# Prologue rework: second block's RMS statistics taken from token rows through a DRAM round trip, with first loads and engine order rearranged

A Trainium2 kernel in raw Bass, reviewed for correctness before it was run.

## The reference

~~~python
import jax, jax.numpy as jnp
from jax import lax
import numpy as np
D_MODEL = 1024
BATCH = 1
SEQ = 4096
DEPTH = 1
DEC_BATCH = 1
DEC_SEQ = 32
PAST_LEN = 4096
CHUNK = 64
D_MIX = D_MODEL
D_A = D_MIX // 2
D_B = D_MIX - D_A
CONV_A = 3
CONV_B = 31
RMS_EPS = 1e-6
LN_EPS = 1e-5
D_IN = 4 * D_A + 3 * D_B
SPLITS = [D_A, 2 * D_A, 3 * D_A, 4 * D_A, 4 * D_A + D_B, 4 * D_A + 2 * D_B]
kernel_name = "hybrid_shortconv_conformerconv_stream_step"
def rms_norm(x, g):
    x32 = x.astype(jnp.float32)
    y = x32 * lax.rsqrt(jnp.mean(x32 * x32, axis=-1, keepdims=True) + RMS_EPS)
    return (y * g.astype(jnp.float32)).astype(x.dtype)
def layer_norm(x, g, b):
    x32 = x.astype(jnp.float32)
    mu = jnp.mean(x32, axis=-1, keepdims=True)
    xc = x32 - mu
    var = jnp.mean(xc * xc, axis=-1, keepdims=True)
    y = xc * lax.rsqrt(var + LN_EPS) * g.astype(jnp.float32) + b.astype(jnp.float32)
    return y.astype(x.dtype)
def causal_dwconv(hist, u, w):
    k1 = w.shape[0] - 1
    xp = jnp.concatenate([hist.astype(u.dtype), u], axis=1)
    y = lax.conv_general_dilated(
        xp, w[:, None, :].astype(u.dtype), window_strides=(1,), padding='VALID',
        dimension_numbers=('NWC', 'WIO', 'NWC'), feature_group_count=u.shape[-1])
    return y, xp[:, xp.shape[1] - k1:, :]
def mixer_layer(x, hist_a, hist_b, norm_g, w_in, conv_a_w, conv_b_w, conv_b_bias,
                ln_b_g, ln_b_b, w_out):
    hn = rms_norm(x, norm_g)
    proj = jnp.einsum('btd,de->bte', hn, w_in.astype(hn.dtype))
    h_a, b_a, c_a, z_a, a_b, g_b, z_b = jnp.split(proj, SPLITS, axis=-1)
    conv_a, new_a = causal_dwconv(hist_a, c_a * h_a, conv_a_w)
    out_a = b_a * conv_a * jax.nn.silu(z_a)
    v_b = a_b * jax.nn.sigmoid(g_b)
    conv_b, new_b = causal_dwconv(hist_b, v_b, conv_b_w)
    s_b = jax.nn.silu(layer_norm(conv_b + conv_b_bias.astype(conv_b.dtype), ln_b_g, ln_b_b))
    out_b = s_b * jax.nn.silu(z_b)
    mixed = jnp.concatenate([out_a, out_b], axis=-1)
    y = jnp.einsum('bte,ed->btd', mixed, w_out.astype(mixed.dtype))
    return x + y, new_a, new_b
def setup_inputs(seed: int = 0) -> dict:
    key = jax.random.key(seed)
    ks = jax.random.split(key, 14)
    f32 = jnp.float32
    return {
        "x_prompt": jax.random.normal(ks[0], (BATCH, SEQ, D_MODEL), f32),
        "x_sample": jax.random.normal(ks[1], (DEC_BATCH, DEC_SEQ, D_MODEL), f32),
        "state_conv_a": jax.random.normal(ks[2], (DEPTH, DEC_BATCH, CONV_A - 1, D_A), f32),
        "state_conv_b": 0.5 * jax.random.normal(ks[3], (DEPTH, DEC_BATCH, CONV_B - 1, D_B), f32),
        "norm_g": 1.0 + 0.02 * jax.random.normal(ks[4], (DEPTH, D_MODEL), f32),
        "w_in": jax.random.normal(ks[5], (DEPTH, D_MODEL, D_IN), f32) * D_MODEL ** -0.5,
        "conv_a_w": jax.random.normal(ks[6], (DEPTH, CONV_A, D_A), f32) * CONV_A ** -0.5,
        "conv_b_w": jax.random.normal(ks[7], (DEPTH, CONV_B, D_B), f32) * CONV_B ** -0.5,
        "conv_b_bias": 0.02 * jax.random.normal(ks[8], (DEPTH, D_B), f32),
        "ln_b_g": 1.0 + 0.02 * jax.random.normal(ks[9], (DEPTH, D_B), f32),
        "ln_b_b": 0.02 * jax.random.normal(ks[10], (DEPTH, D_B), f32),
        "w_out": jax.random.normal(ks[11], (DEPTH, D_MIX, D_MODEL), f32) * D_MIX ** -0.5,
        "final_norm_g": 1.0 + 0.02 * jax.random.normal(ks[12], (D_MODEL,), f32),
    }
def reference(x_prompt, x_sample, state_conv_a, state_conv_b, norm_g, w_in, conv_a_w,
              conv_b_w, conv_b_bias, ln_b_g, ln_b_b, w_out, final_norm_g):
    hp, hs = x_prompt, x_sample
    bp = x_prompt.shape[0]
    pa_list, pb_list, sa_list, sb_list = [], [], [], []
    for l in range(DEPTH):
        zero_a = jnp.zeros((bp, CONV_A - 1, D_A), hp.dtype)
        zero_b = jnp.zeros((bp, CONV_B - 1, D_B), hp.dtype)
        hp, pa, pb = mixer_layer(hp, zero_a, zero_b, norm_g[l], w_in[l], conv_a_w[l],
                                 conv_b_w[l], conv_b_bias[l], ln_b_g[l], ln_b_b[l], w_out[l])
        hs, sa, sb = mixer_layer(hs, state_conv_a[l], state_conv_b[l], norm_g[l], w_in[l],
                                 conv_a_w[l], conv_b_w[l], conv_b_bias[l], ln_b_g[l],
                                 ln_b_b[l], w_out[l])
        pa_list.append(pa); pb_list.append(pb); sa_list.append(sa); sb_list.append(sb)
    y_prompt = rms_norm(hp, final_norm_g)
    y_sample = rms_norm(hs, final_norm_g)
    new_conv_a_prompt = jnp.stack(pa_list, axis=0)
    new_conv_b_prompt = jnp.stack(pb_list, axis=0)
    new_conv_a_sample = jnp.stack(sa_list, axis=0)
    new_conv_b_sample = jnp.stack(sb_list, axis=0)
    return (y_prompt, y_sample, new_conv_a_prompt, new_conv_b_prompt, new_conv_a_sample, new_conv_b_sample)
_drawn_inputs = setup_inputs
def setup_inputs(seed=0):
    import zlib
    import numpy as np
    out = dict(_drawn_inputs(seed))
    spreads = {}
    factors = {'conv_b_bias': 6.37, 'ln_b_g': 8.0, 'ln_b_b': 8.0, 'final_norm_g': 2.888}
    for name, (base, spread) in spreads.items():
        noise = np.random.default_rng([zlib.crc32(name.encode()), seed]).standard_normal(out[name].shape)
        drawn = base * np.exp(spread * noise) if base else spread * noise
        out[name] = __import__('jax').numpy.asarray(drawn.astype(out[name].dtype))
    for name, factor in factors.items():
        out[name] = (out[name] * factor).astype(out[name].dtype)
    return out
~~~

## The kernel before

This version passed the check below.

Parts that the change does not touch are left out, as marked.

~~~python
import concourse.bass as bass
from concourse import mybir
from contextlib import ExitStack
F32 = mybir.dt.float32
F32R = mybir.dt.float32r
I32 = mybir.dt.int32
ALU = mybir.AluOpType
ACT = mybir.ActivationFunctionType
P = 128
D = 1024
KC = D // P
DA = 512
JT = DA // P
SEQ, SAMPLE = 4096, 32
KA, KB = 3, 31
HA, HB = KA - 1, KB - 1
RMS_EPS, LN_EPS = 1e-6, 1e-5
RMS_SCALE = D ** -0.5
BLOCKS = 9
TB = 460
PAD = BLOCKS * TB - SEQ - SAMPLE
S0, P0 = PAD, PAD + SAMPLE
TOK = BLOCKS * TB
STAT_COLS = 4
STAT_ROWS = TB // STAT_COLS
HALF = KC // 2
HC = HALF * P
SECTION = {"h": 0, "b": 1, "c": 2, "z": 3, "a": 4, "g": 5, "zb": 6}
ORDER = [("ga", 0), ("zz", 0), ("hc", 0), ("ga", 1), ("bz", 0), ("hc", 1), ("bz", 1),
# ... lines 30 to 32 left out
UNITS = 5
PERIODS = UNITS * G14
II, III = G14, 4 * G14
PRODUCTS = 7 * (III - II)
# ... lines 37 to 44 left out
FIRST_TILES = [(n, t) for b in range(2) for n in range(2) for t in (2 * b, 2 * b + 1)]
TILE_AT = {nt: c + 1 for c, nt in enumerate(FIRST_TILES + [(n, t) for n in range(2, G14) for t in range(4)])}
# ... lines 47 to 52 left out
CHUNK_OF = [0, 4, 5, 1, 6, 7, 3]
P1, P5, P6, P2, P7, P3, P4 = range(7)
QA, QB, QD, QC = 0, 1, 2, 3
QUARTER = {"A": QA, "B": QB, "D": QD, "C": QC}
TILE_QUARTER = "ADBC"
# ... lines 58 to 82 left out
ACT_AT, DVE_AT, POOL_AT = numbered(act_ops), numbered(dve_ops), numbered(pool_ops)
# ... lines 84 to 92 left out
JOBS = UNITS * JT
ACC_W = [SAMPLE + HB + 2 * TB - P0, 2 * TB, 2 * TB, 2 * TB, TB]
CA_W = [SAMPLE + HA + 2 * TB - P0, 2 * TB, 2 * TB, 2 * TB, TB]
VW, UW = 968, 928
VP, UP = HB + SAMPLE + HB, HA + SAMPLE + HA
# ... lines 98 to 125 left out
TAPS_BEFORE, TAPS_AFTER, JOB_END, TAPS_LEFT = tap_plan()
def conv_sent(job):
    return 32 * (job + 1) if job < JT else 32 * JT + 16 * (job + 1 - JT)
OB = 512
RT = OB // P
OBLOCKS = SEQ // OB
LN_OPS = 18
SAMPLE_ROWS = SEQ // P
RSQRT_SEED = 1597463007.0
ACC_BANK, STAT_BANK = 6, 7
FIRST_BANK = [7, 6]
HI_ORDER = [0, 1, 3, 2, 4, 5, 6]
def build_program(nc, A):
    ctx = ExitStack()
    with ctx:
        def sb(name, shape, dt=F32, scope=ctx):
            return scope.enter_context(nc.sbuf_tensor(name, shape, dt))
        def sb_two(name, shape, scope=ctx):
            with ExitStack() as short:
                split = sb(name, shape, F32R, short)
            return split, sb(f"{name}_f32", shape, F32, scope)
        def sem(name):
            return ctx.enter_context(nc.semaphore(name))
        conv_d = nc.dram_tensor("conv_spill", [DA, TOK], F32).ap()
        zb_d = nc.dram_tensor("zb_spill", [DA, TOK], F32).ap()
        outa_d = nc.dram_tensor("outa_spill", [DA, TOK], F32).ap()
        rstd_d = nc.dram_tensor("rstd_spill", [1, BLOCKS * P * STAT_COLS], F32).ap()
        forms_d = nc.dram_tensor("weight_forms", [G14, P, 8 * 2 * HC], F32).ap()
# ... lines 154 to 200 left out
        hrow = sb("h_rows", [P, 2, D])
        raw = sb("x_rows_again", [P, 2, D])
        cb = [cb0, cb1]
        MIX = [mix1, mix2]
        MIX_F32 = [mix1_f32, mix2_f32]
        ps = ctx.enter_context(nc.psum_tensor("ps", [P, 8, 512], F32))
        acc_ps = ps[:, ACC_BANK:ACC_BANK + 2, :].rearrange("p b t -> p (b t)")
        xf_flat = xf[:, :, :, :].rearrange("p s k t -> p (s k t)")
        xf_flat_f32 = xf_f32[:, :, :, :].rearrange("p s k t -> p (s k t)")
        first_squares = [xf_f32[:, 6, :, :],
                         ring_f32[:, 4:8, :, :].rearrange("p c l m -> p (c l m)")[:, 0:2 * HALF * TB]
                         .rearrange("p (k t) -> p k t", t=TB)]
        def first_stats(b):
            return ps[0:STAT_ROWS, FIRST_BANK[b], 0:STAT_COLS]
        def chunks(g, a, b, f32=False):
            if g % 2:
                return (ring_f32 if f32 else ring)[:, a:b, :, :]
            flat = xf_flat_f32 if f32 else xf_flat
            return flat[:, 2 * HC * a:2 * HC * b].rearrange("p (c l m) -> p c l m", c=b - a, l=2)
        def raw_weights(g, f):
            if g == 1:
                return ring_f32[:, 8, :, :] if f == 0 else row[:, :].rearrange("p (c m) -> p c m", c=2)
            at = (8 + f) * 2 * HC
# ... lines 224 to 226 left out
        def wait_chunks_free(eng, g):
            if g >= 2:
                eng.wait_ge(tile_done, TILE_AT[g - 2, 3])
                eng.wait_ge(forms_out[0][g % 2], 32 * (g // 2))
                eng.wait_ge(forms_out[1][g % 2], 16 * (g // 2))
        def standing_x(b, part, a, e):
            return xf[:, 3 + 2 * b + part, a:e, :]
        def bank_of(n, t):
# ... lines 235 to 255 left out
        def late_after(p):
            return next((r for r in range(p + 1, 4 * G14) if late_slot(r) == late_slot(p)), None)
        def late_split(n, part):
            g = n - III
            if g < 0:
# ... lines 261 to 263 left out
            return (range(4 * g + 4, 4 * g + 6), [4 * g + 6], [4 * g + 7])[part]
        const_in = sem("const_in")
        gain_in = sem("norm_g_in")
        ready0 = sem("pool_consts_ready")
        mean_w_ready = sem("mean_weights_ready")
        first_sq = sem("first_blocks_squared")
        first_sum = sem("first_squares_summed")
        first_stat = sem("first_mean_squares")
        first_spread = sem("first_rstd_spread")
        x01_scaled = sem("x01_scaled")
        x01_hi = sem("x01_hi")
        x01_lo = sem("x01_lo")
        first_x_in = [sem(f"first_x_in_{x}") for x in range(4)]
        st_in = [[sem(f"x_raw_in_{x}_{h}") for h in range(2)] for x in range(4)]
        rows_in = sem("x_row_in")
        row_sq = sem("x_row_squared")
        x_ms = sem("x_mean_square_eps")
        x_rstd = sem("x_rstd")
        rstd_out = sem("x_rstd_out")
        x_spread = sem("x_rstd_spread")
        x_gain = sem("x_times_gain")
        x_scaled = sem("x_scaled")
# ... lines 286 to 482 left out
        def _(sp):
            chan = lambda t: t.rearrange("(j p) k -> p j k", p=P)
            consts = [(wb[:, :, :], chan(A["conv_b_w"])), (wa[:, :, :], chan(A["conv_a_w"])),
                      (hist_b[:, :, :], chan(A["state_conv_b"])), (hist_a[:, :, :], chan(A["state_conv_a"])),
                      (bias_b[:, :], A["conv_b_bias"]),
                      (ln_g[:, :], A["ln_b_g"]), (ln_b[:, :], A["ln_b_b"])]
            def prompt_rows(b):
                at = BLK0 + TB * (b - 1)
                return A["x_prompt"][at:at + TB, :].rearrange("(r c) d -> r c d", c=STAT_COLS)
            def load_row(w, r):
# ... lines 493 to 496 left out
                src = prompt_rows(2 * w + r // STAT_COLS)[:, r % STAT_COLS, :]
                sp.dma_start(row[0:STAT_ROWS, :], src).then_inc(rows_in, 16)
            def load_st(w, x, h):
                if w == 1:
# ... lines 501 to 504 left out
                k = slice(2 * h, 2 * h + 2)
                sp.dma_start(st[:, x, k, :], src[:, k]).then_inc(st_in[x][h], 16)
            def send_rstd(w, b):
                sp.wait_ge(x_rstd, stat_count(w, b) + 2)
                at = P * STAT_COLS * (2 * w + b)
                dst = rstd_d[0, at:at + TB].rearrange("(r c) -> r c", c=STAT_COLS)
                sp.dma_start(dst, x_rs[0:STAT_ROWS, STAT_COLS * b:STAT_COLS * (b + 1)]).then_inc(rstd_out, 16)
            def spread_rstd(w, b):
                sp.wait_ge(rstd_out, 16 * stat_count(w, b))
                need(sp, x_scaled, 8 * (stat_count(w, b) - 1))
                at = P * STAT_COLS * (2 * w + b)
                sp.dma_start(spread[:, 0:TB], rstd_d[:, at:at + TB].to_broadcast([P, TB])).then_inc(x_spread, 16)
            def prepare_x(n, early):
                w, g = unit(n) + 1, n % G14
                if w > 4:
                    return
                if early:
                    if 1 <= g <= 4 * blocks_of(w):
                        if w == 1:
# ... lines 524 to 529 left out
                elif g == 5 or (g == 9 and w < 4):
                    send_rstd(w, (g - 5) // 4)
            def load_w(g):
                if g >= 2:
                    done = 1 if g == 2 else g
# ... lines 535 to 539 left out
            def store_forms(g):
                dst = forms_d[g].rearrange("p (c l m) -> p c l m", c=8, l=2)
                sp.wait_ge(w_lo_w, 2 * g + 2)
                for a, b in ((0, 2), (3, 4)):
                    sp.dma_start(dst[:, a:b], chunks(g, a, b).bitcast(F32)).then_inc(forms_out[0][g % 2], 16)
                sp.wait_ge(w_lo_s, 2 * g + 2)
                sp.dma_start(dst[:, 4:8], chunks(g, 4, 8).bitcast(F32)).then_inc(forms_out[1][g % 2], 16)
            def load_ring(g, c, slot):
                src = forms_d[g].rearrange("p (c l m) -> p c l m", c=8, l=2)
# ... lines 549 to 609 left out
            def load_wo(e):
# ... lines 611 to 613 left out
                sp.dma_start(wo_f32[:, e, 1, :], A["w_out"][P * e:P * (e + 1), :]).then_inc(wo_in[e % 2], 16)
            def load_first(dst, dram, L, j, arrived):
                src = dram[P * j:P * (j + 1), ln_cols(L):ln_cols(L) + OB]
                sp.dma_start(dst[:, j, :], src).then_inc(arrived, 16)
            def first_loads(g, half):
                j = 2 * (g % 2) + half
# ... lines 620 to 639 left out
                src = conv_d.rearrange("(j p) t -> p j t", p=P)[:, :, bass.ds(ln_cols(L), w)]
                sp.dma_start(cb[s][:, :, 0:w], src).then_inc(cb_in[s], 16)
            def load_mix(L, s):
                if not isinstance(L, int) or L >= 2:
                    sp.wait_ge(out_done, RT * (L - 1))
                w = ln_width(L)
                for at, dram, arrived in ((0, outa_d, oa_in), (JT, zb_d, zt_in)):
                    src = dram.rearrange("(j p) t -> p j t", p=P)[:, :, bass.ds(ln_cols(L), w)]
                    sp.dma_start(MIX_F32[s][:, 0, at:at + JT, 0:w], src).then_inc(arrived[s], 16)
            for x in range(2):
                src = A["xT"][0, :, x].rearrange("p (k t) -> p k t", t=TB)
                sp.dma_start(st[:, x, :, :], src).then_inc(first_x_in[x], 16)
            sp.dma_start(gain[:, :], A["norm_g"]).then_inc(gain_in, 16)
            for x in range(2, 4):
                src = A["xT"][1, :, x % 2].rearrange("p (k t) -> p k t", t=TB)
                sp.dma_start(st[:, x, :, :], src).then_inc(first_x_in[x], 16)
            load_w(0)
            load_w(1)
            for dst, src in consts:
                sp.dma_start(dst, src).then_inc(const_in, 16)
            load_w(2)
            store_forms(0)
            store_forms(1)
            for n in range(1, II):
                prepare_x(n, True)
                store_convs(n)
                spill(n - 1)
                prepare_x(n, False)
                if n + 2 < II:
                    load_w(n + 2)
# ... lines 670 to 737 left out
            sp.wait_ge(spill_dc[0], dc_sent(PERIODS - 2))
            sp.dma_start(fgain[:, :], A["final_norm_g"].to_broadcast([P, D])).then_inc(fg_in, 16)
            load_mix(1, 1)
            store_convs(PERIODS)
# ... lines 742 to 752 left out
        def _(pool):
            pool.memset(ones[:, :], 1.0).then_inc(ready0, 1)
            pool.memset(eps[:, :], RMS_EPS).then_inc(ready0, 1)
            pool.memset(ln_eps[:, :], LN_EPS).then_inc(ready0, 1)
            pool.memset(minus_half[:, :], -0.5).then_inc(ready0, 1)
            pool.memset(mean_w_f32[:, :], 1.0 / DA).then_inc(ready0, 1)
            pool.memset(ident[:, :], 0.0).then_inc(ready0, 1)
            pool.wait_ge(ready0, 6)
            pool.affine_select(out=ident[:, :], in_=ident[:, :], compare_op=ALU.not_equal, fill=1.0,
                               base=0, pattern=[[-1, P]], channel_multiplier=1).then_inc(ready0, 1)
            def row_rstd(r, rows, count):
                add = eps[0:rows, :]
                if rows < P:
                    pool.wait_ge(last_sq, 1)
                    add = mean_sq[0:rows, 1 - r:2 - r]
                    pool.tensor_tensor(add, ssq[0:rows, 1 - r:2 - r], eps[0:rows, :], ALU.add).then_inc(last_ms, 1)
                    pool.wait_ge(last_ms, 1)
                pool.wait_ge(h_sumsq, count)
                pool.tensor_tensor(mean_sq[0:rows, r:r + 1], ssq[0:rows, r:r + 1], add,
                                   ALU.add).then_inc(h_ms, 1)
                pool.wait_ge(h_ms, count)
                pool.tensor_tensor(rstd[0:rows, r:r + 1], mean_sq[0:rows, r:r + 1],
                                   minus_half[0:rows, :], ALU.pow).then_inc(h_rstd, 1)
            def x_row_rstd(b, count):
                cols = slice(STAT_COLS * b, STAT_COLS * (b + 1))
                pool.wait_ge(x_ms, count)
                need(pool, rstd_out, 16 * (count - 4))
                pool.tensor_tensor(x_rs[0:STAT_ROWS, cols], x_var[0:STAT_ROWS, cols],
                                   minus_half[0:STAT_ROWS, :].to_broadcast([STAT_ROWS, STAT_COLS]),
                                   ALU.pow).then_inc(x_rstd, 1)
            def x_mean_square(w, b):
                cols = slice(STAT_COLS * b, STAT_COLS * (b + 1))
                pool.wait_ge(row_sq, 8 * (w - 1) + STAT_COLS * (b + 1))
                pool.tensor_tensor(x_var[0:STAT_ROWS, cols], x_sq_sum[0:STAT_ROWS, cols],
                                   eps[0:STAT_ROWS, :].to_broadcast([STAT_ROWS, STAT_COLS]), ALU.add).then_inc(x_ms, 1)
            def x_scale(w, e):
                pool.wait_ge(x_gain, 16 * (w - 1) + e + 1)
                pool.wait_ge(x_spread, 16 * stat_count(w, e // KC))
                part = st[:, e // HALF, e % HALF, :]
                pool.tensor_tensor(part, part, spread[:, 0:TB], ALU.mult).then_inc(x_scaled, 1)
            def prepare_x(n):
                w, g = unit(n) + 1, n % G14
# ... lines 795 to 798 left out
                    x_mean_square(w, b)
                    x_row_rstd(b, stat_count(w, b) + 2)
                if g in (6, 7) or (g in (10, 11) and w < 4):
                    e = {6: 0, 7: 4, 10: 8, 11: 12}[g]
                    for x in range(e, e + 4):
                        x_scale(w, x)
            def weight_sums(g):
                wait_chunks_free(pool, g)
                if g == 1:
                    pool.wait_ge(first_stat, 2)
                for f in range(2):
                    pool.wait_ge(w_in[f][g % 2], 16 * (g // 2 + 1))
                low = lambda c: chunks(g, c, c + 1, True)[:, 0, 1, :]
                w11, w12, w21, w22 = [raw_chunk(g, c) for c in range(4)]
                pool.tensor_tensor(low(4), w21, w22, ALU.add).then_inc(w_sum, 1)
                pool.wait_ge(w_sum, 4 * g + 1)
                pool.tensor_tensor(low(5), low(4), w11, ALU.subtract).then_inc(w_sum, 1)
                pool.tensor_tensor(low(6), w11, w21, ALU.subtract).then_inc(w_sum, 1)
                pool.wait_ge(w_sum, 4 * g + 3)
# ... lines 818 to 831 left out
            def edges(n):
                uu, q = unit(n), which(n)
                job = JT * uu + q
                if kind(n) == "ga":
                    wait_v_free(pool, job)
                    to = v[:, job % 2, 0:HB]
                    if uu == 0:
                        pool.wait_ge(const_in, 112)
                        pool.tensor_copy(to, hist_b[:, q, :]).then_inc(pool_made, 1)
                        pool.memset(v[:, job % 2, HB + SAMPLE:VP], 0.0).then_inc(pool_made, 1)
                    else:
                        pool.wait_ge(pool_made, POOL_AT[period_of(kind(n), uu - 1, q), "carry"])
                        pool.tensor_copy(to, v_carry[:, q, :]).then_inc(pool_made, 1)
                if kind(n) == "hc":
                    wait_u_free(pool, n)
# ... lines 847 to 869 left out
            def carry(n):
# ... lines 871 to 874 left out
                if kind(n) == "ga":
                    at = VW - HB if uu == 0 else 2 * TB
                    pool.tensor_copy(v_carry[:, q, :], v[:, q % 2, at:at + HB]).then_inc(pool_made, 1)
                else:
                    at = UP + BLK0 + TB - HA if uu == 0 else 2 * TB
                    pool.tensor_copy(u_carry[:, q, :], u[:, at:at + HA]).then_inc(pool_made, 1)
            def last_quarter(n):
                s = n % 2
                pool.wait_ge(copied_d, n - II + 1)
                pool.wait_ge(copied_c, n - II + 1)
                pool.tensor_tensor(sets[:, s, QC, :], sets[:, s, QC, :], sets[:, s, QD, :],
                                   ALU.add).then_inc(c22_made, 1)
            def sums(L, s):
                w = ln_width(L)
# ... lines 889 to 891 left out
                pool.tensor_tensor(ta[:, :, 0:w], cb[s][:, 0:2, 0:w], cb[s][:, 2:4, 0:w],
                                   ALU.add).then_inc(ln_sum, 1)
                pool.wait_ge(ln_sum, 2 * L + 1)
                pool.tensor_tensor(ta[:, 0, 0:w], ta[:, 0, 0:w], ta[:, 1, 0:w], ALU.add).then_inc(ln_sum, 1)
            def sum_low(L):
                w = ln_width(L)
# ... lines 898 to 905 left out
            def column_rstd(L):
                pool.wait_ge(ln_cols_var, L + 1)
                pool.tensor_tensor(rstd_cols[:, :], var_cols[:, :], minus_half[:, :].to_broadcast([P, RT]),
                                   ALU.pow).then_inc(ln_cols_rstd, 1)
            def out_weight_low(e):
                pool.wait_ge(wo_hi, e + 1)
                pool.tensor_tensor(wo[:, e, 1, :], wo_f32[:, e, 1, :], wo[:, e, 0, :].bitcast(F32),
                                   ALU.subtract).then_inc(wo_lo, 1)
            x_row_rstd(0, 1)
            x_row_rstd(1, 2)
            pool.wait_ge(x01_lo, 4)
            weight_sums(0)
            pool.wait_ge(x01_lo, 8)
            sums_low(0)
            weight_sums(1)
            sums_low(1)
            for n in range(1, II):
                edges(n - 1)
                if n + 1 < II:
# ... lines 925 to 965 left out
                    row_rstd(rs, rows, R + 1)
                    if r == 0 and more(L, 1):
                        a_low(L + 1, 1 - s)
                    if r == 1 and more(L, 2):
                        sums(L + 2, s)
                        sum_low(L + 2)
            run_steps(pool, step)
        @block.scalar
        def _(act):
            def first_square(b, h):
                act.wait_ge(first_x_in[2 * b + h], 16)
                act.activation(first_squares[b][:, HALF * h:HALF * (h + 1), :], st[:, 2 * b + h, :, :], ACT.Square,
                               scale=RMS_SCALE).then_inc(first_sq, 1)
            def first_mean_square(b):
                act.wait_ge(first_stat, b + 1)
                act.activation(x_var[0:STAT_ROWS, STAT_COLS * b:STAT_COLS * (b + 1)], first_stats(b), ACT.Identity,
                               bias=eps[0:STAT_ROWS, :]).then_inc(x_ms, 1)
            def row_square(w, r):
                act.wait_ge(rows_in, 16 * (8 * (w - 1) + r + 1))
                act.wait_ge(x_ms, 2 * (w - 1) + r // STAT_COLS + 1)
                act.activation(row[0:STAT_ROWS, :], row[0:STAT_ROWS, :], ACT.Square, scale=RMS_SCALE,
                               accum_out=x_sq_sum[0:STAT_ROWS, r:r + 1]).then_inc(row_sq, 1)
            def times_gain(w, e):
                x = e // HALF
                k = e % KC
                act.wait_ge(st_in[x][e % HALF // 2], 16 * w)
                part = st[:, x, e % HALF, :]
                act.activation(part, part, ACT.Copy, scale=gain[:, k:k + 1]).then_inc(x_gain, 1)
            def squares_of_rows(n):
                w, g = unit(n) + 1, n % G14
# ... lines 996 to 1012 left out
            def late_high(r):
                slot = late_slot(r)
                act.wait_ge(ring_in[slot], late_weights_in(r))
                act.activation(ring[:, slot, 0, :], ring_f32[:, slot, 1, :], ACT.Copy).then_inc(late_hi, 1)
            def first_x_high(b, r):
                act.wait_ge(x01_scaled, KC * b + 2 * r + 2)
                act.activation(standing_x(b, 0, 2 * r, 2 * r + 2), st[:, 2 * b + r // 2, 2 * (r % 2):2 * (r % 2) + 2, :],
                               ACT.Copy).then_inc(x01_hi, 1)
# ... lines 1021 to 1035 left out
            FUNC = {"ga": ACT.Sigmoid, "zz": ACT.Silu, "hc": ACT.Copy, "bz": ACT.Silu}
# ... lines 1037 to 1072 left out
            def squares(L, s):
                w = ln_width(L)
                act.wait_ge(ln, ln_event(L, 1))
                act.activation(tb[:, :, 0:w], cb[s][:, 0:2, 0:w], ACT.Square).then_inc(ln_sq, 1)
                act.wait_ge(ln_mean, L + 1)
                act.activation(ta[:, :, 0:w], cb[s][:, 2:4, 0:w], ACT.Square).then_inc(ln_sq, 1)
            def sum_high(L):
                w = ln_width(L)
# ... lines 1081 to 1093 left out
                for j in range(JT):
                    act.activation(cb[s][:, j, 0:w], cb[s][:, j, 0:w], ACT.Silu, scale=ln_g[:, j:j + 1],
                                   bias=ln_b[:, j:j + 1]).then_inc(ln_silu, 1)
            def mixed_b_high(L, s):
                w = ln_width(L)
                act.wait_ge(ln, ln_event(L, 17))
                if isinstance(L, int) and L == 0:
                    act.wait_ge(half_done, 51)
                act.activation(high_of(L, s, JT), cb[s][:, :, 0:mix_width(L)], ACT.Copy).then_inc(b_hi, 1)
            first_square(0, 0)
            first_square(0, 1)
            first_square(1, 0)
            first_square(1, 1)
            act.wait_ge(ready0, 7)
            first_mean_square(0)
            weight_high(0, 0)
            weight_high(0, 1)
            first_x_high(0, 0)
            first_mean_square(1)
            first_x_high(0, 1)
            weight_high(1, 0)
            weight_high(1, 1)
            first_x_high(0, 2)
            first_x_high(0, 3)
            evacuate(0, 0)
            for r in range(4):
                first_x_high(1, r)
            weight_high(0, 2)
            weight_high(0, 3)
            evacuate(0, 2)
            weight_high(1, 2)
            weight_high(1, 3)
            for n in range(1, II):
# ... lines 1127 to 1219 left out
            def last_rows(R, s, rows):
# ... lines 1221 to 1224 left out
                act.activation(out_pair(2)[0:rows, half[0]], hrow[0:rows, s, half[0]], ACT.Square, scale=RMS_SCALE,
                               accum_out=ssq[0:rows, 1 - s:2 - s]).then_inc(last_sq, 1)
                sum_of_high(1, rows, s)
                act.wait_ge(last_h, 6)
                act.activation(out_pair(2)[0:rows, half[1]], hrow[0:rows, s, half[1]], ACT.Square, scale=RMS_SCALE,
                               accum_out=ssq[0:rows, s:s + 1]).then_inc(h_sumsq, 1)
                act.wait_ge(last_g, 2)
                act.wait_ge(h_rstd, R + 1)
                part = raw[0:rows, 1 - s, half[1]]
                act.activation(part, part, ACT.Copy, scale=rstd[0:rows, s:s + 1]).then_inc(last_y, 1)
            def row_square_out(R, s, rows):
                if rows < P:
# ... lines 1237 to 1239 left out
                act.activation(out_pair(2)[0:rows, :], hrow[0:rows, s, :], ACT.Square, scale=RMS_SCALE,
                               accum_out=ssq[0:rows, s:s + 1]).then_inc(h_sumsq, 1)
            def step(L, s):
                for r, tile in enumerate(row_tiles(L)):
# ... lines 1244 to 1248 left out
                            var_high(L + 1)
                    row_square_out(*tile)
                    if more(L, 1) and r < 3:
                        (mixed_a_high, silus, mixed_b_high)[r](L + 1, 1 - s)
                    if more(L, 2) and r == 1:
                        sum_high(L + 2)
            run_steps(act, step)
        @block.vector
        def _(dve):
            def first_sums(b):
                sq = first_squares[b]
                for h in range(2):
                    dve.wait_ge(first_sq, 2 * b + h + 1)
                    a = HALF * h
                    dve.tensor_tensor(sq[:, a:a + 2], sq[:, a:a + 2], sq[:, a + 2:a + 4], ALU.add).then_inc(first_sum, 1)
                dve.wait_ge(first_sum, 4 * b + 2)
                dve.tensor_tensor(sq[:, 0:2], sq[:, 0:2], sq[:, HALF:HALF + 2], ALU.add).then_inc(first_sum, 1)
                dve.wait_ge(first_sum, 4 * b + 3)
                dve.tensor_tensor(sq[:, 0:1], sq[:, 0:1], sq[:, 1:2], ALU.add).then_inc(first_sum, 1)
            def first_x_scale(b, ks=range(KC)):
                dve.wait_ge(gain_in, 16)
                dve.wait_ge(first_spread, b + 1)
                for k in ks:
                    if k % HALF == 0:
                        dve.wait_ge(first_x_in[2 * b + k // HALF], 16)
                    part = st[:, 2 * b + k // HALF, k % HALF, :]
                    dve.scalar_tensor_tensor(part, part, gain[:, k:k + 1], ps[:, FIRST_BANK[b], 0:TB],
                                             ALU.mult, ALU.mult).then_inc(x01_scaled, 1)
            def first_x_low(b, rs=range(4)):
                for r in rs:
                    dve.wait_ge(x01_hi, 4 * b + r + 1)
                    dve.tensor_tensor(standing_x(b, 1, 2 * r, 2 * r + 2),
                                      st[:, 2 * b + r // 2, 2 * (r % 2):2 * (r % 2) + 2, :],
                                      standing_x(b, 0, 2 * r, 2 * r + 2).bitcast(F32),
                                      ALU.subtract).then_inc(x01_lo, 1)
            def weights_low(g, fs=range(2)):
                for f in fs:
                    dve.wait_ge(w_hi_w, 2 * g + f + 1)
# ... lines 1287 to 1289 left out
            def form_sum(w, step):
# ... lines 1291 to 1300 left out
                elif step == 2:
                    dve.wait_ge(xf_lo, 7 * (w - 1) + P1 + 1)
                    dve.tensor_tensor(st[:, 0, :, :], st[:, 2, :, :], st[:, 0, :, :], ALU.add).then_inc(xf_sum, 1)
                else:
                    dve.wait_ge(xf_lo, 7 * (w - 1) + P2 + 1)
# ... lines 1306 to 1477 left out
                dve.wait_ge(ln_silu, 4 * L + 4)
                chained(L, 17, lambda: dve.tensor_tensor(cb[s][:, :, 0:w], cb[s][:, :, 0:w],
                                                         MIX_F32[s][:, 0, JT:, 0:w], ALU.mult))
            def b_low(L, s):
                w = mix_width(L)
                dve.wait_ge(b_hi, L + 1)
                chained(L, 18, lambda: dve.tensor_tensor(MIX[s][:, 0, JT:, 0:w], cb[s][:, :, 0:w],
                                                         high_of(L, s, JT).bitcast(F32), ALU.subtract))
            first_ln = {7: centre, 8: square_sums, 11: normalise, 12: gate, 13: b_low}
            first_sums(0)
            first_sums(1)
            first_x_scale(0, range(HALF))
            weights_low(0, [0])
            first_x_low(0, range(2))
            weights_low(0, [1])
            first_x_scale(0, range(HALF, KC))
            first_x_low(0, range(2, 4))
            weights_low(1)
            first_x_scale(1)
            first_x_low(1)
            dve.wait_ge(ready0, 7)
            dve.tensor_copy(mean_w[:, :], mean_w_f32[:, :]).then_inc(mean_w_ready, 1)
            dve.wait_ge(const_in, 112)
            for n in range(1, II):
# ... lines 1502 to 1635 left out
        def _(pe):
            def split_product(out, terms, start=True, stop=True, goes_on=False):
                mm = None
                for x, (ahi, alo, bhi, blo) in enumerate(terms):
                    pe.matmul(out, ahi, bhi, start=(start and x == 0), stop=False, skip_group_check=goes_on)
                    pe.matmul(out, ahi, blo, start=False, stop=False, skip_group_check=goes_on)
                    mm = pe.matmul(out, alo, bhi, start=False, stop=(stop and x == len(terms) - 1),
                                   skip_group_check=goes_on)
                return mm
            def first_statistics(b):
                pe.wait_ge(first_sum, 4 * b + 4)
                sq = first_squares[b][:, 0, :].rearrange("p (r c) -> p c r", c=STAT_COLS)
                for c in range(STAT_COLS):
                    mm = pe.matmul(first_stats(b)[:, c:c + 1], sq[:, c, :], ones[:, :], start=True, stop=True)
                mm.then_inc(first_stat, 1)
            def first_rstd(b):
                pe.wait_ge(x_rstd, b + 1)
                to = ps[:, FIRST_BANK[b], 0:TB].rearrange("p (r c) -> p c r", c=STAT_COLS)
                for c in range(STAT_COLS):
                    col = STAT_COLS * b + c
                    mm = pe.matmul(to[:, c, :], x_rs[0:STAT_ROWS, col:col + 1].to_broadcast([STAT_ROWS, P]),
                                   ident[0:STAT_ROWS, 0:STAT_ROWS], start=True, stop=True)
                mm.then_inc(first_spread, 1)
            def weight_cols(chunk, k):
                cols = slice(P * k, P * (k + 1))
                return chunk[:, 0, cols], chunk[:, 1, cols]
            def standing_part(n, t, rs):
                b, f = t // 2, t % 2
                cols = tile_cols(n, t)
                for r in rs:
# ... lines 1666 to 1672 left out
                if rs[-1] == 3:
                    mm.then_inc(tile_done, 1)
            def standing_tile(n, t):
                if t < 2:
# ... lines 1677 to 1737 left out
            def channel_mean(L, split, done):
                w, dst = ln_width(L), ps[:, STAT_BANK, :]
                pe.matmul(dst[:, 0:w], mean_w[:, :], split[:, 1, 0:w], start=True, stop=False)
                pe.matmul(dst[:, 0:w], mean_w[:, :], split[:, 0, 0:w], start=False, stop=True).then_inc(done, 1)
            def mean(L):
                pe.wait_ge(ln_sum_lo, L + 1)
# ... lines 1744 to 1747 left out
            def column_sums(L):
                pe.wait_ge(ln, ln_event(L, 3))
                for c in range(RT):
                    mm = pe.matmul(ps[:, STAT_BANK, c:c + 1], tb[:, 0, P * c:P * (c + 1)], ones[:, :],
                                   start=True, stop=True)
                mm.then_inc(ln_cols_sum, 1)
            def column_spread(L):
                pe.wait_ge(ln_cols_rstd, L + 1)
                for c in range(RT):
                    mm = pe.matmul(ps[:, STAT_BANK, P * c:P * (c + 1)], rstd_cols[:, c:c + 1].to_broadcast([P, P]),
                                   ident[:, :], start=True, stop=True)
                mm.then_inc(ln_var, 1)
            pe.wait_ge(ready0, 7)
            first_statistics(0)
            first_rstd(0)
            first_statistics(1)
            for _ in range(10):
                pe.matmul(ps[:, 5, 0:P], ident[:, :], ident[:, :], start=True, stop=True)
            for rs in (range(2), range(2, 4)):
                for t in range(2):
                    pe.wait_ge(w_lo_w, t + 1)
                    standing_part(0, t, rs)
                    if t == 0 and rs[0] == 0:
                        first_rstd(1)
            for n, t in FIRST_TILES[2:] + [(n, t) for n in range(2, II) for t in range(4)]:
                standing_tile(n, t)
            for n in range(II, III):
                for i in range(7):
                    strassen_product(n, i)
            for n in range(III, PERIODS):
                if n == III + 7:
                    pe.wait_ge(mean_w_ready, 1)
                    pe.wait_ge(taps_done, KB * 4 * JT)
# ... lines 1781 to 1787 left out
            def sample_rows_out(L, s):
# ... lines 1789 to 1792 left out
                for half_d in range(2):
                    cols = slice(512 * half_d, 512 * half_d + 512)
                    for e in range(KC):
                        mm = pe.matmul(ps[0:SAMPLE, ACC_BANK + half_d, :], mx[:, 0, e, SAMPLE:2 * SAMPLE], wo[:, e, 1, cols],
                                       start=e == 0, stop=e == KC - 1)
                    mm.then_inc(last_cross, 1)
                    for e in range(KC):
                        mm = pe.matmul(ps[0:2 * SAMPLE, half_d, :], mx[:, 0, e, 0:2 * SAMPLE], wo[:, e, 0, cols],
                                       start=e == 0, stop=e == KC - 1)
                    mm.then_inc(last_half, 1)
            def rows_out(L, s, r, R, rs):
                if r == 0:
                    pe.wait_ge(a_lo, L + 1)
# ... lines 1806 to 1841 left out
def kernel(**inputs):
# ... lines 1843 to 1876 left out
    for name, a in arrays.items():
        feed[f"in_{name}"] = a
        A[name] = nc.dram_tensor(f"in_{name}", a.shape, _mybir.dt.from_np(a.dtype), kind="ExternalInput").ap()
    for name, shape in outs.items():
        A[name] = nc.dram_tensor(f"out_{name}", shape, F32, kind="ExternalOutput").ap()
# ... lines 1882 to 1887 left out
~~~

## The change

The prologue normalises the first two token blocks before the main loop starts. The new version shortens the path to the first product. Block 0 arrives in four smaller pieces that are squared and summed as they land, while block 1's mean squares now come from token-major rows with one accumulating Square per row group. Block 1's reciprocal norms go out to `rstd_d` and come back broadcast into `spread`, as later units already do, so the second PSUM bank, the ring-sized squares buffer and the second set of statistics matmuls are dropped.

~~~diff
--- before.py
+++ after.py
@@ -132,9 +132,9 @@
 LN_OPS = 18
 SAMPLE_ROWS = SEQ // P
 RSQRT_SEED = 1597463007.0
 ACC_BANK, STAT_BANK = 6, 7
-FIRST_BANK = [7, 6]
+FIRST_BANK = 7
 HI_ORDER = [0, 1, 3, 2, 4, 5, 6]
 def build_program(nc, A):
     ctx = ExitStack()
     with ctx:
@@ -206,13 +206,11 @@
         ps = ctx.enter_context(nc.psum_tensor("ps", [P, 8, 512], F32))
         acc_ps = ps[:, ACC_BANK:ACC_BANK + 2, :].rearrange("p b t -> p (b t)")
         xf_flat = xf[:, :, :, :].rearrange("p s k t -> p (s k t)")
         xf_flat_f32 = xf_f32[:, :, :, :].rearrange("p s k t -> p (s k t)")
-        first_squares = [xf_f32[:, 6, :, :],
-                         ring_f32[:, 4:8, :, :].rearrange("p c l m -> p (c l m)")[:, 0:2 * HALF * TB]
-                         .rearrange("p (k t) -> p k t", t=TB)]
-        def first_stats(b):
-            return ps[0:STAT_ROWS, FIRST_BANK[b], 0:STAT_COLS]
+        first_squares = xf_f32[:, 6, :, :]
+        first_rows = ring_f32[0:STAT_ROWS, 4:8, :, :].rearrange("p c l m -> p c (l m)")
+        first_stats = ps[0:STAT_ROWS, FIRST_BANK, 0:STAT_COLS]
         def chunks(g, a, b, f32=False):
             if g % 2:
                 return (ring_f32 if f32 else ring)[:, a:b, :, :]
             flat = xf_flat_f32 if f32 else xf_flat
@@ -269,12 +267,16 @@
         first_sq = sem("first_blocks_squared")
         first_sum = sem("first_squares_summed")
         first_stat = sem("first_mean_squares")
         first_spread = sem("first_rstd_spread")
+        first_rows_in = [sem(f"first_rows_in_{c}") for c in range(STAT_COLS)]
+        first_row_sq = sem("first_rows_squared")
+        first_rstd_out = sem("first_rstd_out")
+        first_rstd_in = sem("first_rstd_in")
         x01_scaled = sem("x01_scaled")
         x01_hi = sem("x01_hi")
         x01_lo = sem("x01_lo")
-        first_x_in = [sem(f"first_x_in_{x}") for x in range(4)]
+        first_x_in = [sem(f"first_x_in_{x}") for x in range(6)]
         st_in = [[sem(f"x_raw_in_{x}_{h}") for h in range(2)] for x in range(4)]
         rows_in = sem("x_row_in")
         row_sq = sem("x_row_squared")
         x_ms = sem("x_mean_square_eps")
@@ -510,8 +512,10 @@
                 dst = rstd_d[0, at:at + TB].rearrange("(r c) -> r c", c=STAT_COLS)
                 sp.dma_start(dst, x_rs[0:STAT_ROWS, STAT_COLS * b:STAT_COLS * (b + 1)]).then_inc(rstd_out, 16)
             def spread_rstd(w, b):
                 sp.wait_ge(rstd_out, 16 * stat_count(w, b))
+                if stat_count(w, b) == 1:
+                    sp.wait_ge(x01_scaled, 2 * KC)
                 need(sp, x_scaled, 8 * (stat_count(w, b) - 1))
                 at = P * STAT_COLS * (2 * w + b)
                 sp.dma_start(spread[:, 0:TB], rstd_d[:, at:at + TB].to_broadcast([P, TB])).then_inc(x_spread, 16)
             def prepare_x(n, early):
@@ -645,19 +649,28 @@
                 w = ln_width(L)
                 for at, dram, arrived in ((0, outa_d, oa_in), (JT, zb_d, zt_in)):
                     src = dram.rearrange("(j p) t -> p j t", p=P)[:, :, bass.ds(ln_cols(L), w)]
                     sp.dma_start(MIX_F32[s][:, 0, at:at + JT, 0:w], src).then_inc(arrived[s], 16)
+            for r in range(4):
+                src = A["xT"][0, :, r // 2].rearrange("p (k t) -> p k t", t=TB)
+                k = slice(2 * (r % 2), 2 * (r % 2) + 2)
+                sp.dma_start(st[:, r // 2, k, :], src[:, k]).then_inc(first_x_in[r], 16)
+            sp.dma_start(gain[:, :], A["norm_g"]).then_inc(gain_in, 16)
+            load_w(0)
+            for c in range(STAT_COLS):
+                sp.dma_start(first_rows[:, c, :], prompt_rows(1)[:, c, :]).then_inc(first_rows_in[c], 16)
+            load_w(1)
             for x in range(2):
-                src = A["xT"][0, :, x].rearrange("p (k t) -> p k t", t=TB)
-                sp.dma_start(st[:, x, :, :], src).then_inc(first_x_in[x], 16)
-            sp.dma_start(gain[:, :], A["norm_g"]).then_inc(gain_in, 16)
-            for x in range(2, 4):
-                src = A["xT"][1, :, x % 2].rearrange("p (k t) -> p k t", t=TB)
-                sp.dma_start(st[:, x, :, :], src).then_inc(first_x_in[x], 16)
-            load_w(0)
-            load_w(1)
+                src = A["xT"][1, :, x].rearrange("p (k t) -> p k t", t=TB)
+                sp.dma_start(st[:, 2 + x, :, :], src).then_inc(first_x_in[4 + x], 16)
             for dst, src in consts:
                 sp.dma_start(dst, src).then_inc(const_in, 16)
+            sp.wait_ge(x_rstd, 2)
+            at = P * STAT_COLS
+            dst = rstd_d[0, at:at + TB].rearrange("(r c) -> r c", c=STAT_COLS)
+            sp.dma_start(dst, x_rs[0:STAT_ROWS, STAT_COLS:2 * STAT_COLS]).then_inc(first_rstd_out, 16)
+            sp.wait_ge(first_rstd_out, 16)
+            sp.dma_start(spread[:, 0:TB], rstd_d[:, at:at + TB].to_broadcast([P, TB])).then_inc(first_rstd_in, 16)
             load_w(2)
             store_forms(0)
             store_forms(1)
             for n in range(1, II):
@@ -775,8 +788,10 @@
                                    minus_half[0:rows, :], ALU.pow).then_inc(h_rstd, 1)
             def x_row_rstd(b, count):
                 cols = slice(STAT_COLS * b, STAT_COLS * (b + 1))
                 pool.wait_ge(x_ms, count)
+                if count == 4:
+                    pool.wait_ge(first_rstd_out, 16)
                 need(pool, rstd_out, 16 * (count - 4))
                 pool.tensor_tensor(x_rs[0:STAT_ROWS, cols], x_var[0:STAT_ROWS, cols],
                                    minus_half[0:STAT_ROWS, :].to_broadcast([STAT_ROWS, STAT_COLS]),
                                    ALU.pow).then_inc(x_rstd, 1)
@@ -804,9 +819,9 @@
                         x_scale(w, x)
             def weight_sums(g):
                 wait_chunks_free(pool, g)
                 if g == 1:
-                    pool.wait_ge(first_stat, 2)
+                    pool.wait_ge(first_row_sq, STAT_COLS)
                 for f in range(2):
                     pool.wait_ge(w_in[f][g % 2], 16 * (g // 2 + 1))
                 low = lambda c: chunks(g, c, c + 1, True)[:, 0, 1, :]
                 w11, w12, w21, w22 = [raw_chunk(g, c) for c in range(4)]
@@ -911,8 +926,11 @@
                 pool.wait_ge(wo_hi, e + 1)
                 pool.tensor_tensor(wo[:, e, 1, :], wo_f32[:, e, 1, :], wo[:, e, 0, :].bitcast(F32),
                                    ALU.subtract).then_inc(wo_lo, 1)
             x_row_rstd(0, 1)
+            pool.wait_ge(first_row_sq, STAT_COLS)
+            pool.tensor_tensor(x_var[0:STAT_ROWS, STAT_COLS:2 * STAT_COLS], x_sq_sum[0:STAT_ROWS, STAT_COLS:2 * STAT_COLS],
+                               eps[0:STAT_ROWS, :].to_broadcast([STAT_ROWS, STAT_COLS]), ALU.add).then_inc(x_ms, 1)
             x_row_rstd(1, 2)
             pool.wait_ge(x01_lo, 4)
             weight_sums(0)
             pool.wait_ge(x01_lo, 8)
@@ -971,16 +989,20 @@
                         sum_low(L + 2)
             run_steps(pool, step)
         @block.scalar
         def _(act):
-            def first_square(b, h):
-                act.wait_ge(first_x_in[2 * b + h], 16)
-                act.activation(first_squares[b][:, HALF * h:HALF * (h + 1), :], st[:, 2 * b + h, :, :], ACT.Square,
-                               scale=RMS_SCALE).then_inc(first_sq, 1)
-            def first_mean_square(b):
-                act.wait_ge(first_stat, b + 1)
-                act.activation(x_var[0:STAT_ROWS, STAT_COLS * b:STAT_COLS * (b + 1)], first_stats(b), ACT.Identity,
+            def first_square(r):
+                act.wait_ge(first_x_in[r], 16)
+                act.activation(first_squares[:, 2 * r:2 * r + 2, :], st[:, r // 2, 2 * (r % 2):2 * (r % 2) + 2, :],
+                               ACT.Square, scale=RMS_SCALE).then_inc(first_sq, 1)
+            def first_mean_square():
+                act.wait_ge(first_stat, 1)
+                act.activation(x_var[0:STAT_ROWS, 0:STAT_COLS], first_stats, ACT.Identity,
                                bias=eps[0:STAT_ROWS, :]).then_inc(x_ms, 1)
+            def first_row_square(c):
+                act.wait_ge(first_rows_in[c], 16)
+                act.activation(first_rows[:, c, :], first_rows[:, c, :], ACT.Square, scale=RMS_SCALE,
+                               accum_out=x_sq_sum[0:STAT_ROWS, STAT_COLS + c:STAT_COLS + c + 1]).then_inc(first_row_sq, 1)
             def row_square(w, r):
                 act.wait_ge(rows_in, 16 * (8 * (w - 1) + r + 1))
                 act.wait_ge(x_ms, 2 * (w - 1) + r // STAT_COLS + 1)
                 act.activation(row[0:STAT_ROWS, :], row[0:STAT_ROWS, :], ACT.Square, scale=RMS_SCALE,
@@ -1099,23 +1121,24 @@
                 act.wait_ge(ln, ln_event(L, 17))
                 if isinstance(L, int) and L == 0:
                     act.wait_ge(half_done, 51)
                 act.activation(high_of(L, s, JT), cb[s][:, :, 0:mix_width(L)], ACT.Copy).then_inc(b_hi, 1)
-            first_square(0, 0)
-            first_square(0, 1)
-            first_square(1, 0)
-            first_square(1, 1)
-            act.wait_ge(ready0, 7)
-            first_mean_square(0)
+            for r in range(4):
+                first_square(r)
             weight_high(0, 0)
             weight_high(0, 1)
+            act.wait_ge(ready0, 7)
+            first_mean_square()
+            first_row_square(0)
+            first_row_square(1)
+            first_row_square(2)
             first_x_high(0, 0)
-            first_mean_square(1)
             first_x_high(0, 1)
+            first_row_square(3)
+            first_x_high(0, 2)
+            first_x_high(0, 3)
             weight_high(1, 0)
             weight_high(1, 1)
-            first_x_high(0, 2)
-            first_x_high(0, 3)
             evacuate(0, 0)
             for r in range(4):
                 first_x_high(1, r)
             weight_high(0, 2)
@@ -1254,27 +1277,31 @@
                         sum_high(L + 2)
             run_steps(act, step)
         @block.vector
         def _(dve):
-            def first_sums(b):
-                sq = first_squares[b]
-                for h in range(2):
-                    dve.wait_ge(first_sq, 2 * b + h + 1)
-                    a = HALF * h
-                    dve.tensor_tensor(sq[:, a:a + 2], sq[:, a:a + 2], sq[:, a + 2:a + 4], ALU.add).then_inc(first_sum, 1)
-                dve.wait_ge(first_sum, 4 * b + 2)
-                dve.tensor_tensor(sq[:, 0:2], sq[:, 0:2], sq[:, HALF:HALF + 2], ALU.add).then_inc(first_sum, 1)
-                dve.wait_ge(first_sum, 4 * b + 3)
+            def first_sums():
+                sq = first_squares
+                for r in range(1, 4):
+                    dve.wait_ge(first_sq, r + 1)
+                    need(dve, first_sum, r - 1)
+                    dve.tensor_tensor(sq[:, 0:2], sq[:, 0:2], sq[:, 2 * r:2 * r + 2], ALU.add).then_inc(first_sum, 1)
+                dve.wait_ge(first_sum, 3)
                 dve.tensor_tensor(sq[:, 0:1], sq[:, 0:1], sq[:, 1:2], ALU.add).then_inc(first_sum, 1)
             def first_x_scale(b, ks=range(KC)):
                 dve.wait_ge(gain_in, 16)
-                dve.wait_ge(first_spread, b + 1)
+                if b == 0:
+                    dve.wait_ge(first_spread, 1)
+                    rs = ps[:, FIRST_BANK, 0:TB]
+                else:
+                    dve.wait_ge(first_rstd_in, 16)
+                    rs = spread[:, 0:TB]
                 for k in ks:
-                    if k % HALF == 0:
-                        dve.wait_ge(first_x_in[2 * b + k // HALF], 16)
+                    if b == 0 and k % 2 == 0:
+                        dve.wait_ge(first_x_in[k // 2], 16)
+                    if b == 1 and k % HALF == 0:
+                        dve.wait_ge(first_x_in[4 + k // HALF], 16)
                     part = st[:, 2 * b + k // HALF, k % HALF, :]
-                    dve.scalar_tensor_tensor(part, part, gain[:, k:k + 1], ps[:, FIRST_BANK[b], 0:TB],
-                                             ALU.mult, ALU.mult).then_inc(x01_scaled, 1)
+                    dve.scalar_tensor_tensor(part, part, gain[:, k:k + 1], rs, ALU.mult, ALU.mult).then_inc(x01_scaled, 1)
             def first_x_low(b, rs=range(4)):
                 for r in rs:
                     dve.wait_ge(x01_hi, 4 * b + r + 1)
                     dve.tensor_tensor(standing_x(b, 1, 2 * r, 2 * r + 2),
@@ -1483,14 +1510,12 @@
                 dve.wait_ge(b_hi, L + 1)
                 chained(L, 18, lambda: dve.tensor_tensor(MIX[s][:, 0, JT:, 0:w], cb[s][:, :, 0:w],
                                                          high_of(L, s, JT).bitcast(F32), ALU.subtract))
             first_ln = {7: centre, 8: square_sums, 11: normalise, 12: gate, 13: b_low}
-            first_sums(0)
-            first_sums(1)
+            first_sums()
+            weights_low(0)
             first_x_scale(0, range(HALF))
-            weights_low(0, [0])
             first_x_low(0, range(2))
-            weights_low(0, [1])
             first_x_scale(0, range(HALF, KC))
             first_x_low(0, range(2, 4))
             weights_low(1)
             first_x_scale(1)
@@ -1641,20 +1666,19 @@
                     pe.matmul(out, ahi, blo, start=False, stop=False, skip_group_check=goes_on)
                     mm = pe.matmul(out, alo, bhi, start=False, stop=(stop and x == len(terms) - 1),
                                    skip_group_check=goes_on)
                 return mm
-            def first_statistics(b):
-                pe.wait_ge(first_sum, 4 * b + 4)
-                sq = first_squares[b][:, 0, :].rearrange("p (r c) -> p c r", c=STAT_COLS)
+            def first_statistics():
+                pe.wait_ge(first_sum, 4)
+                sq = first_squares[:, 0, :].rearrange("p (r c) -> p c r", c=STAT_COLS)
                 for c in range(STAT_COLS):
-                    mm = pe.matmul(first_stats(b)[:, c:c + 1], sq[:, c, :], ones[:, :], start=True, stop=True)
+                    mm = pe.matmul(first_stats[:, c:c + 1], sq[:, c, :], ones[:, :], start=True, stop=True)
                 mm.then_inc(first_stat, 1)
-            def first_rstd(b):
-                pe.wait_ge(x_rstd, b + 1)
-                to = ps[:, FIRST_BANK[b], 0:TB].rearrange("p (r c) -> p c r", c=STAT_COLS)
+            def first_rstd():
+                pe.wait_ge(x_rstd, 1)
+                to = ps[:, FIRST_BANK, 0:TB].rearrange("p (r c) -> p c r", c=STAT_COLS)
                 for c in range(STAT_COLS):
-                    col = STAT_COLS * b + c
-                    mm = pe.matmul(to[:, c, :], x_rs[0:STAT_ROWS, col:col + 1].to_broadcast([STAT_ROWS, P]),
+                    mm = pe.matmul(to[:, c, :], x_rs[0:STAT_ROWS, c:c + 1].to_broadcast([STAT_ROWS, P]),
                                    ident[0:STAT_ROWS, 0:STAT_ROWS], start=True, stop=True)
                 mm.then_inc(first_spread, 1)
             def weight_cols(chunk, k):
                 cols = slice(P * k, P * (k + 1))
@@ -1757,19 +1781,16 @@
                     mm = pe.matmul(ps[:, STAT_BANK, P * c:P * (c + 1)], rstd_cols[:, c:c + 1].to_broadcast([P, P]),
                                    ident[:, :], start=True, stop=True)
                 mm.then_inc(ln_var, 1)
             pe.wait_ge(ready0, 7)
-            first_statistics(0)
-            first_rstd(0)
-            first_statistics(1)
-            for _ in range(10):
+            first_statistics()
+            first_rstd()
+            for _ in range(8):
                 pe.matmul(ps[:, 5, 0:P], ident[:, :], ident[:, :], start=True, stop=True)
             for rs in (range(2), range(2, 4)):
                 for t in range(2):
                     pe.wait_ge(w_lo_w, t + 1)
                     standing_part(0, t, rs)
-                    if t == 0 and rs[0] == 0:
-                        first_rstd(1)
             for n, t in FIRST_TILES[2:] + [(n, t) for n in range(2, II) for t in range(4)]:
                 standing_tile(n, t)
             for n in range(II, III):
                 for i in range(7):
~~~

## The check

The check is the build for the chip, then a run in the instruction-level simulator with its race detector on. The run must end, and the outputs must be finite and agree with the reference within bounds. The ways it can end:

A. it passes
B. a data race: two accesses to the same memory (SBUF, PSUM or DRAM) that nothing orders, a PSUM bank conflict among them
C. a semaphore race: a wait that different increments can meet, or an increment or clear that is not ordered with a wait and can change what the wait sees
D. deadlock or hang: instructions wait on each other for ever, whether the build finds the cycle, the simulator stops, or the run times out
E. NaN or inf turns up in an output or on the way
F. wrong values: finite, but they differ from the reference by more than the check allows
G. a read of memory that was never written or still holds another tile's data, or an access out of bounds
H. the build refuses the kernel: no space, an operand or instruction that the hardware rules do not allow, or a check of the builder such as low-precision accumulation
I. the chip stops the program with an error

## The review, before the run

The risk lies in buffers that the prologue now shares with unit 1, and in the new cross-engine chain.

**`spread`.**
- SP writes it after `sp.wait_ge(first_rstd_out, 16)`, and DVE reads it after `dve.wait_ge(first_rstd_in, 16)`.
- The next writer is `spread_rstd(1, 0)`, where `need(sp, x_scaled, 0)` gives no protection. The added `sp.wait_ge(x01_scaled, 2 * KC)` closes this: `x01_scaled` gets 4 + 4 + 8 = 16 increments, and 16 means the last read is done.
- `send_rstd` waits for `stat_count + 2`, so the first later block has count 1 and the `== 1` test hits the right call.

**`x_rs` columns 4:8.**
- Pool writes them, and the SP DMA reads them after `x_rstd` reaches 2.
- The next Pool write is count 4, guarded by `pool.wait_ge(first_rstd_out, 16)`.
- Columns 0:4 are read by PE. The count-3 write follows through `first_spread`, `x01_scaled`, `x01_hi` and `x01_lo`.

**`rstd_d`.** Offset 512 is slot 2·0+1, and later units start at slot 2. The read waits for the write's full 16, which the Trainium skill's "DMA: Bandwidth & Descriptors" page requires.

**`x_ms`, with two incrementers.** ACT gives the first increment. Pool's comes only after its own `x_row_rstd(0, 1)` has waited for 1, so the order is fixed. `row_square(1, r)` with r ≥ 4 waits for 2, which covers Pool's read of `x_sq_sum[:, 4:8]`.

**Ring slots 4:8.** `first_rows` is 115 × 4 × 1024. Each DMA has its own semaphore. ACT squares in place, and Pool's sums for g = 1 wait for `first_row_sq` 4. The raw weights for g = 1 use slot 8 and `row`, so they do not overlap.

**`first_squares` (xf slot 6).**
- `first_sums` waits for `first_sq` 2, 3, 4 and for `first_sum` 1, 2, 3 before each dependent add. The total is 4, and PE waits for 4.
- `first_x_low(1)` overwrites the slot only after DVE has seen `first_spread`, hence after PE's read.
- DVE's in-place scaling of `st` follows its wait for `first_sq` 4, so ACT has finished reading.

**PSUM bank 7.** PE writes the statistics and ACT reads them. PE rewrites the bank after `x_rstd` 1, and DVE reads after `first_spread`. Bank 6 has left the prologue. Each spread matmul writes its own columns with `start=True` and none accumulates, so clearing the written-bits harms nothing.

**Deadlock.**
- `first_row_square(3)` sits behind `first_x_high(0, 1)`, which needs `x01_scaled` 4. That needs `weights_low(0)` and `first_spread` 1.
- Those need only block 0's loads, `load_w(0)` and Pool's first power, which comes before Pool's wait for `first_row_sq`.
- SP's wait for `x_rstd` 2 comes after every load this chain uses: x, gain, weights 0 and 1, and rows.
- `first_x_high(1, r)` follows `evacuate(0, 0)`, whose tiles need only `w_lo_w` 2 and block 0's low parts. `weights_low(1)` needs `weight_high(1, ·)`, now behind `first_x_high(0, 3)`, which DVE serves first. No cycle was found.

**Indices.**
- Block 0 holds 12 pad, 32 sample and 416 prompt tokens. With BLK0 = 416, as `VW = 968` implies, `prompt_rows(1)` is rows 416 to 875, which is block 1.
- Token 4r + c sits at row r, column c, and the DRAM view restores that order.
- `first_x_in` 0 to 3 covers k pairs, and 4 and 5 cover block 1's halves.

**Numerics and legality.** Square with D^-0.5, then eps, then power −0.5 is the same formula in fp32. The broadcast fills all 460 columns on all partitions. The new operand shapes match ones already used by `load_row`, `send_rstd` and `x_mean_square`. Nine semaphores are added and no SBUF.

**Least trust:** `spread` is now live earlier than before, and its allocation is not shown. Sharing space with something used at start would be a race. An omitted wait for a second `first_stat` or `first_spread` would hang. Nothing visible suggests either.

A 0.80, B 0.07, C 0.02, D 0.04, E 0.01, F 0.02, G 0.01, H 0.02, I 0.01

Forecast: A.

## The result

The version passed the check. It also gave the right result on a Trainium2 chip.

## Which parts matter

Each of these was run through the same check:

- the change without its part at lines 649 to 808 (from `for x in range(2):`) of the kernel before: deadlocked ("DeadlockException: Deadlock detected! / simulate(): machine quiescent with 45 timeline(s) still parked — deadlock: /   core 0 I-1504: parked on SemWait { wait: SyncWait { sync_type: semaphore, id: 112, ant_name: Some("first_rows_squared"), wait_mode: sem_ge_imm, wait_value: Some(4), wait_reg: None }, receive_overhead_ns: 35 }")
- the change without its part at lines 915 to 1117 (from `x_row_rstd(1, 2)`) of the kernel before: was refused by the build ("IndexError: too many indices for AP: access pattern is 2-dimensional, but 3 were indexed /   line 1895, in kernel: build_program(nc, A) /   line 988, in build_program: @block.scalar")
- the change without its part at lines 1258 to 1492 (from `def first_sums(b):`) of the kernel before: was refused by the build ("AssertionError: TensorTensor input 0 (xf_f32) accesses 8 partitions starting at partition 1; an SBUF/PSUM operand of a non-DMA instruction must start at partition 0 (up to 128 partitions), 64 (up to 64) or 32 or 96 (up to 32) /   line 1901, in kernel: build_program(nc, A) /   line 1279, in build_program: @block.vector")

## Why

The pass, and the right result on a Trainium2 chip, show that the parts work together. What orders each risky place can be read from the code.

**Supply of block 1's statistics.** SP issues four row loads, each with `.then_inc(first_rows_in[c], 16)`. ACT squares them after `act.wait_ge(first_rows_in[c], 16)`. Pool then meets `pool.wait_ge(first_row_sq, STAT_COLS)`.

The run that kept the old SP loads decides this link. ACT's `first_row_square(0)` comes after `first_mean_square()`. With the old loads nothing increments `first_rows_in`, so ACT cannot pass it. Pool's wait comes after `x_row_rstd(0, 1)`, and that is where the printed message finds a timeline parked: "first_rows_squared", value 4. Pool is the waiter and ACT the holder, with the missing load behind ACT.

**No cycle in the new order.** On ACT, `first_row_square(3)` stands after `first_x_high(0, 1)`, which waits for `x01_scaled` 4.
- DVE reaches those four scalings after `first_sums()` and `weights_low(0)`, and waits there for `first_spread` 1.
- PE gives `first_spread` after `x_rstd` 1. Pool computes that before its own wait on `first_row_sq`.
- SP's `sp.wait_ge(x_rstd, 2)` stands after every load this chain uses. Placed before the row loads, it would close a cycle. Not run.

**`spread` and `rstd_d`.** SP stores the norms and executes `sp.wait_ge(first_rstd_out, 16)` before the broadcast load. DVE waits for `first_rstd_in` 16. Dropping the first wait would let the load read DRAM before the store lands. Not run.

**Reuse by unit 1.** The added `sp.wait_ge(x01_scaled, 2 * KC)` counts 4 + 4 + 8 = 16. It protects `spread` directly, but an older chain does so too: Pool passes `pool.wait_ge(x01_lo, 8)` before its main loop, and so before `x_rstd` can reach 3, which `send_rstd` needs. DVE gives the eighth `x01_lo` only after all its scalings.

The same chain covers the `count == 4` guard on `x_rs`. Block 1's scalings need `first_rstd_in`, which SP starts only after `first_rstd_out` 16. Whether the check passes without either guard is not run alone.

**Ring slots 4:8.** `weight_sums(1)` waits for four squares. Pool has already waited for the same value before `x_row_rstd(1, 2)`, so this wait too is a second fence in program order. ACT's own writes to these slots for group 1 come after `first_row_square(3)` in its stream, and what orders them is their wait for `w_sum`, which Pool raises for group 1 only after its wait for `first_row_sq`.

**Shared counter `x_ms`.** ACT gives 1. Pool adds the second only after waiting for 1 in `x_row_rstd(0, 1)`, so the values have one order.

**Shape of `first_squares`.** It is now one access pattern and no longer a list, so every user must drop the block index. The two other runs show the slip. The old ACT code fails with "too many indices for AP". The old DVE code turns the index into a partition: "accesses 8 partitions starting at partition 1".

The runs drop whole groups of edits. They do not settle which single wait is needed, nor is the placement of `spread`, which is left out above, tested by them.

## On a chip

The version also gave the right result on a Trainium2 chip, so correctness in that run is settled; other DMA timings and the speed gained rest on nothing shown. The DRAM round trip is sound in principle because the Trainium skill's page "DMA: Bandwidth & Descriptors" says only the full completion count means that the data has landed, and the code waits for 16 at each hop.

## The review in hindsight

The forecast of A was right. A step that held was the deadlock trace: `first_row_square(3)` stands behind a wait for `x01_scaled` 4, which needs block 0's loads, the gain, the first weights and Pool's first power but not block 1's rows, and SP's wait for `x_rstd` 2 stands after all the loads that this chain uses.

There is one omission, not an error. The review wrote that "The added `sp.wait_ge(x01_scaled, 2 * KC)` closes this", and called the count 4 write guarded; both statements are true. Both orders also follow from `pool.wait_ge(x01_lo, 8)`, which Pool passes before the main loop. Following that wait back through DVE to `first_rstd_in` would have shown that those two added waits are second fences.

The doubt over `spread` being live earlier was fair, since its allocation is not printed; the pass answers it.

## What to carry to other kernels

When a change moves a producer to another engine or through DRAM, list every semaphore it adds and find the instruction that increments it: in the run with the old loads, ACT's wait on `first_rows_in` had lost its supply, and Pool parked on `first_row_sq` behind it. When a shared name changes from a list to a single access pattern, check every user's indexing, because an old block index can become a partition index, as the build's refusal of the old DVE code showed. For a DRAM round trip, look for the wait on the store's full count before the load; the Trainium skill's DMA page says queue order is no substitute.
